# A change to a kernel

A Trainium2 kernel in Tile. Each change is traced through the code before it is run; then its result is given, and at the end why.

## The inputs

From the reference program:

~~~python
D_MODEL = 1024
BATCH = 1
SEQ = 1024
DEPTH = 1
DEC_BATCH = 8
DEC_SEQ = 8
PAST_LEN = 8192
PAGE_SIZE = 128
MIX_WIDTH = D_MODEL
A_GROUPS = 4
A_WIDTH = MIX_WIDTH // 2
A_CH = A_WIDTH // A_GROUPS
CHUNK = 128
R_HEADS = 4
R_WIDTH = MIX_WIDTH - A_WIDTH
R_DK = R_WIDTH // R_HEADS
R_DV = R_WIDTH // R_HEADS
RET_CHUNK = 128
ROPE_BASE = 10000.0
IN_WIDTH = 2 * A_WIDTH + 4 * R_WIDTH
N_MEM = 256
CA_HEADS = 4
CA_DH = D_MODEL // CA_HEADS
PEER_HEADS = 8
PEER_KEYS = 128
PEER_EXPERTS = PEER_KEYS * PEER_KEYS
PEER_TOPK = 16
PEER_DKEY = 256
PEER_DHALF = PEER_DKEY // 2
PEER_BLOCK = 128
ALPHA = (2 * DEPTH) ** 0.25
BETA = (8 * DEPTH) ** -0.25
LN_EPS = 1e-5
kernel_name = 'hybrid_gmlp_retention_peer_step'
_first_inputs = setup_inputs
_narrow_inputs = setup_inputs
~~~

The reference program's inputs, by name, type and shape:

~~~text
x_prompt: float32 [1, 1024, 1024]
x_sample: float32 [8, 8, 1024]
mem_prompt: float32 [1, 256, 1024]
cache_mem_k: float32 [1, 8, 256, 4, 256]
cache_mem_v: float32 [1, 8, 256, 4, 256]
state_ret: float32 [1, 8, 4, 128, 128]
w_in: float32 [1, 1024, 3072]
w_s: float32 [1, 4, 128, 128]
b_s: float32 [1, 4, 128]
gate_ln_g: float32 [1, 4, 128]
gate_ln_b: float32 [1, 4, 128]
ret_gn_g: float32 [1, 4, 128]
ret_gn_b: float32 [1, 4, 128]
w_o: float32 [1, 1024, 1024]
ln1_g: float32 [1, 1024]
ln1_b: float32 [1, 1024]
ca_wq: float32 [1, 1024, 1024]
ca_wk: float32 [1, 1024, 1024]
ca_wv: float32 [1, 1024, 1024]
ca_wo: float32 [1, 1024, 1024]
ln2_g: float32 [1, 1024]
ln2_b: float32 [1, 1024]
peer_wq: float32 [1, 1024, 2048]
peer_subkeys: float32 [1, 8, 2, 128, 128]
peer_u: float32 [1, 16384, 1024]
peer_v: float32 [1, 16384, 1024]
ln3_g: float32 [1, 1024]
ln3_b: float32 [1, 1024]
~~~

## The kernel

This version passes the check below. Parts that the changes do not touch are left out, as marked.

~~~python
from contextlib import ExitStack
import numpy as np
import concourse.bass as bass
import concourse.tile as tile
from concourse import mybir
from concourse._compat import with_exitstack
F32 = mybir.dt.float32
I32 = mybir.dt.int32
U32 = mybir.dt.uint32
AF = mybir.ActivationFunctionType
ALU = mybir.AluOpType
AX = mybir.AxisListType
D = 1024
NT = 8
SMP = 8
KB = 8
QK = 2
ALPHA = 2.0 ** 0.25
EPS = 1e-5
GAM = [1.0 - 2.0 ** (-5.0 - h) for h in range(4)]
BATCHES = [[0], [1, 2], [3, 4], [5, 6], [7, 8]]
NWB = 6
NG = 6
LAG = 4
NFL = 4
NEG = -3.0e38
def rows(t):
    return 64 if t == SMP else 128
C_OFF = {}
def _consts():
    f = np.float32
    i = np.arange(128, dtype=np.float64)
    cols = []
    off = [0]
    def put(name, a):
        a = np.asarray(a, np.float64).astype(f)
        full = np.zeros((128, int(np.prod(a.shape[1:]))), f)
        full[: a.shape[0]] = a.reshape(a.shape[0], -1)
        C_OFF[name] = (off[0], full.shape[1])
        off[0] += full.shape[1]
        cols.append(full)
    put("ident", np.eye(128))
    inv = (f(1.0) / (f(10000.0) ** (np.arange(64, dtype=f) / f(64)))).astype(f)
    pos = np.zeros((9, 128), f)
    for t in range(8):
        pos[t] = np.arange(128) + 128 * t
    pos[8] = 8192 + np.arange(128) % 8
    ang = (pos[:, :, None] * inv[None, None, :]).astype(f)
    global ROT
    ROT = np.ascontiguousarray(np.stack([np.cos(ang), np.sin(ang)], 2).reshape(9, 128, 128).astype(f))
    g = np.array(GAM)
    s = i[:64] % 8
    bb = i[:64] // 8
    put("qd", np.stack([g[None] ** (i[:, None] + 1), np.pad(g[None] ** (s[:, None] + 1), ((0, 64), (0, 0)))], 1))
    put("kd", np.stack([g[None] ** (127 - i[:, None]), np.pad(g[None] ** (7 - s[:, None]), ((0, 64), (0, 0)))], 1))
    m = (i[None, :] >= i[:, None])[:, None, :] * g[None, :, None] ** (-(i[:, None, None] + 1))
    put("mask", m)
    ms = ((s[None, :] >= s[:, None]) & (bb[None, :] == bb[:, None]))[:, None, :] * g[None, :, None] ** (-(s[:, None, None] + 1))
    put("mask_s", ms)
    put("tri", (i[None, :] >= i[:, None]) * 1.0)
    put("tri_s", ((s[None, :] >= s[:, None]) & (bb[None, :] == bb[:, None])) * 1.0)
    put("bm", (bb[:, None] == np.arange(8)[None]) * 1.0)
    put("i16", np.tile(np.arange(16.0)[None], (128, 1)))
    return np.concatenate(cols, 1)
CONST = _consts()
class Weights:
    def __init__(self, nc, pool, seq, src):
        self.nc, self.pool, self.seq, self.src = nc, pool, seq, src
        self.tiles = {}
        self.loaded = 0
        self.done = 0
        self.load()
    def load(self):
        while self.loaded < len(self.seq) and self.loaded < self.done + NWB:
            name, c, q = self.seq[self.loaded]
            w = self.pool.tile([128, QK, 512], F32, name="w", tag="w", bufs=NWB)
            self.nc.sync.dma_start(w, self.src[name][c, q])
            self.tiles[self.loaded] = w
            self.loaded += 1
    def mm(self, i, p, lT, last):
        for k in range(KB):
            u = (KB // QK) * i + k // QK
            self.nc.tensor.matmul(p, lhsT=lT(k), rhs=self.tiles[u][:, k % QK, :], start=k == 0, stop=k == KB - 1)
            if last and k % QK == QK - 1:
                del self.tiles[u]
                self.done += 1
                self.load()
@with_exitstack
def body(ctx: ExitStack, tc: tile.TileContext, a):
    nc = tc.nc
    sb = ctx.enter_context(tc.tile_pool(name="sb", bufs=1))
    ps = ctx.enter_context(tc.tile_pool(name="ps", bufs=1, space=bass.MemoryType.PSUM))
    dr = ctx.enter_context(tc.tile_pool(name="dr", bufs=1, space=bass.MemoryType.DRAM))
    ctx.enter_context(tc.manual_schedule())
    def T(shape, tag, bufs=1, dt=F32):
        return sb.tile(shape, dt, name=tag, tag=tag, bufs=bufs)
    def MM():
        return ps.tile([128, 512], F32, name="mm", tag="mm", bufs=3)
    def SM():
        return ps.tile([128, 512], F32, name="sm", tag="sm", bufs=3)
    def bc(ap1d, n, P=128):
        return bass.AP(tensor=ap1d.tensor, offset=ap1d.offset, ap=[[0, P], [1, n]])
    cst = T([128, CONST.shape[1]], "cst")
    nc.scalar.dma_start(cst, a["const"])
    def C(name, P=128):
        o, n = C_OFF[name]
        return cst[:P, o:o + n]
    ident = C("ident")
    i16 = C("i16")
    qdv = C("qd").rearrange("p (t h) -> p t h", t=2)
    kdv = C("kd").rearrange("p (t h) -> p t h", t=2)
    maskv = C("mask").rearrange("p (h i) -> p h i", h=4)
    maskv_s = C("mask_s").rearrange("p (h i) -> p h i", h=4)
    seq = []
    plan = []
    for bi, batch in enumerate(BATCHES):
        for name, n in (("w_in", 6), ("wk", 2), ("wv", 2), ("w_o", 2), ("wq", 2), ("wo", 2), ("pq", 4)):
            if name in ("wk", "wv") and bi:
# ... lines 119 to 129 left out
    S = T([128, 4, 128], "S")
    gl = T([128, 4, 512], "gl")
    diag = None
    mhalf = T([128, 1], "mhalf")
    nc.vector.memset(mhalf, -0.5)
    def load_small():
        nc.scalar.dma_start(wsT, a["wsT"])
        nc.scalar.dma_start(wsS, a["wsS"])
        nc.scalar.dma_start(bsT, a["bsT"])
        nc.scalar.dma_start(bsS, a["bsS"])
        for j, n in enumerate(("gate_ln_g", "gate_ln_b", "ret_gn_g", "ret_gn_b")):
            nc.scalar.dma_start(gl[:, j, :], bc(a[n], 512))
        nc.vector.tensor_tensor(wsT, wsT, C("tri").unsqueeze(1).to_broadcast([128, 4, 128]), op=ALU.mult)
        nc.vector.tensor_tensor(wsS, wsS, C("tri_s", 64).unsqueeze(1).to_broadcast([64, 4, 64]), op=ALU.mult)
        nc.vector.memset(S, 0.0)
    done = {}
    st = {}
    def stats(src, P, n, tag):
        b = T([128, 2, 6], "bn_" + tag, 2)
        w = min(n, 512)
        for j in range(n // w):
            nc.vector.bn_stats(b[:P, j, :], src[:, j * w:(j + 1) * w])
        mv = T([128, 4], "mv_" + tag, 3)
        nc.vector.bn_aggr(mv[:P, 0:2], b[:P, :n // w, :].rearrange("p a b -> p (a b)"))
        nc.vector.tensor_scalar(mv[:P, 2:3], mv[:P, 1:2], EPS, None, op0=ALU.add)
        nc.gpsimd.tensor_tensor(mv[:P, 2:3], mv[:P, 2:3], mhalf[:P], op=ALU.pow)
        nc.vector.scalar_tensor_tensor(mv[:P, 3:4], mv[:P, 0:1], -1.0, mv[:P, 2:3], op0=ALU.mult, op1=ALU.mult)
        return mv
    def norm(out, src, mv, P):
        nc.scalar.activation(out, src, AF.Identity, bias=mv[:P, 3:4], scale=mv[:P, 2:3])
    def transposes(src, P, n):
        p = SM()
        for j in range(n):
            nc.tensor.transpose(p[:, j * P:(j + 1) * P], src[:P, j * 128:(j + 1) * 128], ident[:P, :P])
        return p
    def post_gate(t, c, p):
        P = rows(t)
# ... lines 167 to 189 left out
    def post_ret(t, h, p):
        P = rows(t)
# ... lines 192 to 211 left out
        nc.scalar.activation(kd, k, AF.Copy, scale=kdv[:P, kind, h:h + 1])
        yield
        tp = SM()
        nc.tensor.transpose(tp[:, 0:P], q, ident[:P, :P])
        nc.tensor.transpose(tp[:, 128:128 + P], k, ident[:P, :P])
        qk = T([128, 2, 128], "g2", 3)
        nc.scalar.activation(qk[:, :, :P], tp[:, :256].rearrange("p (a b) -> p a b", a=2)[:, :, :P], AF.Copy)
        if smp:
            S8 = T([128, 8, 128], "ckv", 3)
            nc.sync.dma_start(S8, a["state"].rearrange("(b h) p e -> h p b e", h=4)[h])
            nc.vector.tensor_copy(st["dg"][:, h % 2, :].rearrange("p (b x) -> p b x", x=72)[:, :, 0:8],
                                  tp[:, :64].rearrange("p (b x) -> p b x", x=8))
            vm = T([128, 8, 128], "ckv", 3)
            nc.vector.tensor_tensor(vm[:64], v.unsqueeze(1).to_broadcast([64, 8, 128]),
                                    C("bm", 64).unsqueeze(2).to_broadcast([64, 8, 128]), op=ALU.mult)
        yield
        ip = SM()
        nc.tensor.matmul(ip[:P, :P], lhsT=qk[:, 1, :P], rhs=qk[:, 0, :P], start=True, stop=True)
        im = T([128, 128], "im", 2)
        nc.vector.tensor_mul(im[:P, :P], ip[:P, :P], (maskv_s if smp else maskv)[:P, h, :])
        yield
        op = SM()
        nc.tensor.matmul(op[:P, :128], lhsT=im[:P, :P], rhs=v, start=True, stop=False)
        if smp:
            for b in range(8):
                nc.tensor.matmul(op[:P, :128], lhsT=st["dg"][:, h % 2, b * 64:b * 64 + 64], rhs=S8[:, b, :],
                                 start=False, stop=b == 7)
            sn = T([128, 8, 128], "ckv", 3)
            for j in range(2):
                kv = SM()
                nc.tensor.matmul(kv, lhsT=kd, rhs=vm[:64, 4 * j:4 * j + 4, :].rearrange("p a b -> p (a b)"),
                                 start=True, stop=True)
                nc.vector.scalar_tensor_tensor(sn[:, 4 * j:4 * j + 4, :].rearrange("p a b -> p (a b)"),
                                               S8[:, 4 * j:4 * j + 4, :].rearrange("p a b -> p (a b)"), GAM[h] ** 8, kv,
                                               op0=ALU.mult, op1=ALU.add)
            nc.scalar.dma_start(a["rs_out"].rearrange("(b h) p e -> h p b e", h=4)[h], sn)
# ... lines 248 to 255 left out
        mv = stats(op[:P, :128], P, 128, "r")
        on = T([128, 128], "on", 2)
# ... lines 258 to 263 left out
    def to_aT(src, t, key):
        P = rows(t)
        aT = T([128, 8, 128], "aT", 3)
        st[key, t] = aT
        for j in range(2):
            p = transposes(src[:, j * 512:(j + 1) * 512], P, 4)
            dst = aT[:, 4 * j:4 * j + 4, :P]
            nc.scalar.activation(dst, p[:, :4 * P].rearrange("p (a b) -> p a b", a=4), AF.Copy)
    def post_cat(t):
        to_aT(st.pop(("cat", t)), t, "catT")
        yield
    def xslice(t):
        return a["xs"] if t == SMP else a["xp"][t * 128:(t + 1) * 128, :]
    def post_res(t, c, p, key, res, which):
        P = rows(t)
# ... lines 279 to 293 left out
        mv = stats(pre[:P], P, 1024, "l")
# ... lines 295 to 298 left out
        if key == "x2":
            x2 = dr.tile([P, 1024], F32, name=f"x2d{t}")
            nc.sync.dma_start(x2, pre[:P])
            done["x2", t] = x2
        else:
            st[key, t] = pre
        yield
        to_aT(pre[:P], t, key + "T")
        yield
    def load_ln(which):
        g = T([128, 2, 1024], "lng", 1)
        for j, n in enumerate("gb"):
            nc.sync.dma_start(g[:, j, :], bc(a[f"ln{which}_{n}"], 1024))
        st["ln", which] = g
    def softmax(sc, P):
# ... lines 314 to 325 left out
    def post_att(t, c, p):
        P = rows(t)
# ... lines 328 to 330 left out
        tp = transposes(qc[:P], P, 4)
# ... lines 332 to 340 left out
        tp = transposes(pr[:P], P, 4)
# ... lines 342 to 347 left out
        for d in range(4):
            for mb in range(2):
                nc.tensor.matmul(cp[:, d * 128:(d + 1) * 128],
                                 lhsT=memv[:, mb, c * 512 + d * 128:c * 512 + (d + 1) * 128],
                                 rhs=pT[:, (d // 2) * 2 + mb, :], start=mb == 0, stop=mb == 1)
        nc.scalar.activation(st["caT", t][:, 4 * c:4 * c + 4, :P], cp[:, :4 * P].rearrange("p (a b) -> p a b", a=4),
                             AF.Copy)
        yield
    def post_att_s(c, p):
        t = SMP
        dg = st["dg"]
        dgv = dg.rearrange("p d (b x) -> p d b x", x=72)[:, :, :, 0:8]
        qc = T([128, 512], "g1", 3)
        nc.scalar.activation(qc[:64], p[:64], AF.Copy, scale=1.0 / 16.0)
        if c == 0:
            st["caT", t] = T([128, 8, 128], "aT", 3)
        tp = transposes(qc[:64], 64, 4)
        qT = T([128, 4, 128], "g2", 3)
        nc.scalar.activation(qT[:, :, :64], tp[:, :256].rearrange("p (a b) -> p a b", a=4), AF.Copy)
        sc = SM()
        for h in range(2):
            nc.vector.tensor_copy(dgv, qT[:, 2 * h:2 * h + 2, :64].rearrange("p d (b x) -> p d b x", x=8))
            for b in range(8):
                kb = T([128, 2, 256], "ckv", 3)
                nc.sync.dma_start(kb, a["ckT"][b, 2 * c + h])
                for j in range(2):
                    nc.tensor.matmul(sc[:64, h * 256:(h + 1) * 256], lhsT=dg[:, j, b * 64:b * 64 + 64], rhs=kb[:, j, :],
                                     start=b == 0 and j == 0, stop=b == 7 and j == 1)
        pr = softmax(sc, 64)
        tp = transposes(pr[:64], 64, 4)
        pT = T([128, 4, 128], "g4", 2)
        nc.scalar.activation(pT[:, :, :64], tp[:, :256].rearrange("p (a b) -> p a b", a=4), AF.Copy)
        cp = SM()
        for h in range(2):
            nc.vector.tensor_copy(dgv, pT[:, 2 * h:2 * h + 2, :64].rearrange("p d (b x) -> p d b x", x=8))
            for b in range(8):
                vb = T([128, 2, 256], "ckv", 3)
                nc.sync.dma_start(vb, a["cv"][b].rearrange("(mb p) d -> p mb d", p=128)[:, :, c * 512 + h * 256:c * 512 + h * 256 + 256])
                for mb in range(2):
                    nc.tensor.matmul(cp[:64, h * 256:(h + 1) * 256], lhsT=dg[:, mb, b * 64:b * 64 + 64], rhs=vb[:, mb, :],
                                     start=b == 0 and mb == 0, stop=b == 7 and mb == 1)
        ca = T([128, 512], "g1", 3)
        nc.scalar.activation(ca[:64], cp[:64], AF.Copy)
        cp = transposes(ca[:64], 64, 4)
        nc.scalar.activation(st["caT", t][:, 4 * c:4 * c + 4, :64], cp[:, :256].rearrange("p (a b) -> p a b", a=4), AF.Copy)
        yield
    def post_peer(t, c, p, sub):
        P = rows(t)
        if c == 0:
            st["eid", t] = T([128, 128], "eid", 2)
            done["gw", t] = T([128, 128], "gw", NFL)
            done["ix", t] = T([128, 128], "ix", NFL, I32)
            done["ixT", t] = T([128, 128], "ixT", NFL, I32)
        q = T([128, 512], "g1", 3)
        nc.scalar.activation(q[:P], p[:P], AF.Copy)
        yield
        tp = transposes(q[:P], P, 4)
        qT = T([128, 4, 128], "g2", 3)
        nc.scalar.activation(qT[:, :, :P], tp[:, :4 * P].rearrange("p (a b) -> p a b", a=4), AF.Copy)
# ... lines 407 to 449 left out
        ij = T([128, 2, 2, 16], "ij", 2)
        siv = sif[:P].rearrange("p (h c) e -> p c h e", c=2)
        for w in range(2):
# ... lines 453 to 456 left out
            for j in range(2):
                nc.vector.tensor_tensor(oh[:P, j], oh[:P, j], siv[:, w, j, :].unsqueeze(1).to_broadcast([P, 16, 16]),
                                        op=ALU.mult)
            nc.vector.tensor_reduce(ij[:P, w], oh[:P], axis=AX.X, op=ALU.add)
        eid = st["eid", t]
        nc.vector.scalar_tensor_tensor(eid[:P, c * 32:(c + 1) * 32].rearrange("p (h e) -> p h e", h=2), ij[:P, 0], 128.0,
                                       ij[:P, 1], op0=ALU.mult, op1=ALU.add)
        nc.vector.tensor_copy(done["ix", t][:P, c * 32:(c + 1) * 32], eid[:P, c * 32:(c + 1) * 32])
        gw = done["gw", t]
        sm = T([128, 4], "smx", 2)
        nc.vector.tensor_scalar(sm[:P, 0:2], fv[:P, :, 0], -1.0, None, op0=ALU.mult)
        for j in range(2):
            nc.scalar.activation(gw[:P, c * 32 + j * 16:c * 32 + j * 16 + 16], fv[:P, j, :], AF.Exp, bias=sm[:P, j:j + 1],
                                 accum_out=sm[:P, 2 + j:3 + j])
        nc.vector.reciprocal(sm[:P, 2:4], sm[:P, 2:4])
        for j in range(2):
            nc.vector.tensor_scalar(gw[:P, c * 32 + j * 16:c * 32 + j * 16 + 16],
                                    gw[:P, c * 32 + j * 16:c * 32 + j * 16 + 16], sm[:P, 2 + j:3 + j], None, op0=ALU.mult)
        done["u", t, c] = True
        yield
        if c == 3:
            tp = SM()
            nc.tensor.transpose(tp[:, :P], eid[:P], ident[:P, :P])
            nc.vector.tensor_copy(done["ixT", t][:, :P], tp[:, :P])
            done["v", t] = True
        yield
    active = []
    def add(t, g):
        active.append((t, g))
        step_all()
    def step_all():
        for e in list(active):
            try:
                next(e[1])
            except StopIteration:
                active.remove(e)
    def drain(t):
        while any(e[0] == t for e in active):
            step_all()
    def post_mem(which, c, mb, p):
        mk = T([128, 512], "g1", 3)
        nc.scalar.activation(mk, p, AF.Copy)
        nc.scalar.dma_start(a["mk_out" if which == "wk" else "mv_out"][mb * 128:(mb + 1) * 128, c * 512:(c + 1) * 512], mk)
        if which == "wv":
            nc.vector.tensor_copy(memv[:, mb, c * 512:(c + 1) * 512], mk)
            yield
            return
        yield
        tp = transposes(mk, 128, 4)
        nc.vector.tensor_copy(memkT[:, 4 * c:4 * c + 4, mb * 128:(mb + 1) * 128], tp.rearrange("p (a b) -> p a b", a=4))
        yield
    W = Weights(nc, sb, seq, a)
    def front():
        memT = [T([128, 8, 128], "ckv", 3) for _ in range(2)]
        for i, (bi, name, c) in enumerate(plan):
            batch = BATCHES[bi]
            if name == "w_in" and c == 0:
                while fin[0] < batch[-1] + 1 - NFL:
                    yield None
                for t in batch:
                    P = rows(t)
                    aT = T([128, 8, 128], "aT", 3)
                    nc.sync.dma_start(aT[:, :, :P], a["xsT"] if t == SMP else a["xpT"][t])
                    st["xT", t] = aT
                    st["cat", t] = T([128, 1024], "nat", 4)
                    st["rot", t] = T([128, 128], "rot", 3)
                    nc.scalar.dma_start(st["rot", t], a["rot"][t])
                if bi == 0:
                    load_small()
                    for mb in range(2):
                        nc.sync.dma_start(memT[mb], a["memT"][mb])
                if SMP in batch:
                    st["dg"] = T([128, 2, 576], "dg")
                    nc.vector.memset(st["dg"], 0.0)
            if name == "pq":
                sub = T([128, 4, 128], "sub", 2)
                nc.sync.dma_start(sub, a["subT"][:, 4 * c:4 * c + 4, :])
            if name == "w_o" and c == 0:
                load_ln(1)
            if name == "wo" and c == 0:
                load_ln(2)
            if name in ("wk", "wv"):
                for mb in range(2):
                    p = MM()
                    W.mm(i, p, lambda k: memT[mb][:, k, :], mb == 1)
                    add("m", post_mem(name, c, mb, p))
                    yield 7.5
                continue
            if name == "wq" and c == 0:
                drain("m")
            for t in batch:
                P = rows(t)
# ... lines 549 to 569 left out
                yield 9.0
        while active:
            step_all()
            yield 3.0
    fin = [0]
    jobs = []
    for t in range(9):
        P = rows(t)
        for k in range(128):
            jobs.append(("u", t, k))
        for r in range(32):
            for c in range(P // 32):
                jobs.append(("v", t, c * 32 + r))
    lng3 = T([128, 2, 1024], "lng3")
    def gathers():
        for j, n in enumerate("gb"):
            nc.sync.dma_start(lng3[:, j, :], bc(a[f"ln3_{n}"], 1024))
        Z = T([128, 16, 64], "Z")
        nc.vector.memset(Z, 0.0)
        bufs = {}
        x2s = {}
        hd = {}
        comb = {}
        wT = {}
        def use(m):
            kind, t, i = jobs[m]
            P = rows(t)
            g = bufs.pop(m)
            if kind == "u":
                if i == 0:
                    hd[t] = T([128, 128], "hd", 1)
                nc.vector.tensor_tensor_reduce(out=g[:P], in0=g[:P], in1=x2s[t][:P], scale=1.0, scalar=0.0, op0=ALU.mult,
                                               op1=ALU.add, accum_out=hd[t][:P, i:i + 1])
                if i == 127:
                    nc.scalar.activation(hd[t][:P], hd[t][:P], AF.Gelu_apprx_tanh)
                    nc.vector.tensor_mul(hd[t][:P], hd[t][:P], done["gw", t][:P])
                    tp = SM()
                    nc.tensor.transpose(tp[:, :P], hd[t][:P], ident[:P, :P])
                    wT[t] = T([128, 128], "wT", 1)
                    nc.vector.tensor_copy(wT[t][:, :P], tp[:, :P])
            else:
                c, r = i // 32, i % 32
                if i == 0:
                    comb[t] = [ps.tile([128, 512], F32, name="cb", tag="cb", bufs=2) for _ in range(2)]
                z = (r % 4) * 4
                if c == 0:
                    nc.vector.tensor_copy(Z[:, z:z + P // 32, 31], wT[t][:, :P].rearrange("p (c r) -> p r c", r=32)[:, r, :])
                for n in range(2):
                    nc.tensor.matmul(comb[t][n][32 * c:32 * c + 32, :], lhsT=Z[:, z + c, 31 - r:63 - r], rhs=g[:, n * 512:(n + 1) * 512],
                                     start=r == 0, stop=r == 31, tile_position=(0, 32 * c))
                if i == P - 1:
                    fin[0] = t + 1
                    y = x2s.pop(t)
                    for n in range(2):
                        nc.vector.scalar_tensor_tensor(y[:P, n * 512:(n + 1) * 512], y[:P, n * 512:(n + 1) * 512], ALPHA,
                                                       comb[t][n][:P], op0=ALU.mult, op1=ALU.add)
                    mv = stats(y[:P], P, 1024, "y")
                    norm(y[:P], y[:P], mv, P)
                    nc.vector.tensor_mul(y[:P], y[:P], lng3[:P, 0, :])
                    nc.vector.tensor_add(y[:P], y[:P], lng3[:P, 1, :])
                    nc.scalar.dma_start(a["ys_out"] if t == SMP else a["yp_out"][t * 128:(t + 1) * 128, :], y[:P])
        for m in range(len(jobs) + LAG):
            if m < len(jobs):
                kind, t, i = jobs[m]
                P = rows(t)
                need = ("u", t, i // 32) if kind == "u" else ("v", t)
                while need not in done:
                    yield None
                if kind == "u" and i == 0:
                    x2s[t] = T([128, 1024], "x2g", 2)
                    nc.sync.dma_start(x2s[t][:P], done["x2", t])
                g = T([128, 1024], "gbuf", NG)
                bufs[m] = g
                if kind == "u":
                    nc.gpsimd.indirect_dma_start(out=g[:P], out_offset=None, in_=a["U"],
                                                 in_offset=bass.IndirectOffsetOnAxis(ap=done["ix", t][:P, i:i + 1], axis=0))
                else:
                    nc.gpsimd.indirect_dma_start(out=g, out_offset=None, in_=a["V"],
                                                 in_offset=bass.IndirectOffsetOnAxis(ap=done["ixT", t][:, i:i + 1], axis=0))
            if m >= LAG:
                use(m - LAG)
            yield 1.5
    clocks = {"f": 0.0, "g": 0.0}
    gens = {"f": front(), "g": gathers()}
    while gens:
        n = min(gens, key=lambda s: clocks[s])
        try:
            d = next(gens[n])
        except StopIteration:
            del gens[n]
# ... lines 660 to 664 left out
def _w(w, n):
    w = w.reshape(KB // QK, QK, 128, n, 512)
    return np.ascontiguousarray(w.transpose(3, 0, 2, 1, 4))
def kernel(**inp):
# ... lines 669 to 673 left out
    A = np.arange(1024).reshape(2, 4, 128)
    R = np.arange(1024, 3072).reshape(4, 4, 128)
    cols = np.concatenate([np.concatenate([A[0, 2 * c], A[0, 2 * c + 1], A[1, 2 * c], A[1, 2 * c + 1]]) for c in range(2)]
                          + [R[:, h].reshape(-1) for h in range(4)])
    ins = {
# ... lines 679 to 690 left out
        "wsS": np.tile(x["w_s"][0][:, :8, :8], (1, 8, 8)).transpose(2, 0, 1),
        "bsT": x["b_s"][0].T,
        "bsS": np.tile(x["b_s"][0][:, :8], (1, 8)).T,
        "subT": x["peer_subkeys"][0].reshape(16, 128, 128).transpose(2, 0, 1),
        "U": x["peer_u"][0],
        "V": x["peer_v"][0],
    }
    for n in ("gate_ln_g", "gate_ln_b", "ret_gn_g", "ret_gn_b", "ln1_g", "ln1_b", "ln2_g", "ln2_b", "ln3_g", "ln3_b"):
        ins[n] = x[n].reshape(-1)
    for n, s, k in (("w_o", "w_o", 2), ("wq", "ca_wq", 2), ("wk", "ca_wk", 2), ("wv", "ca_wv", 2), ("wo", "ca_wo", 2),
                    ("pq", "peer_wq", 4)):
# ... lines 702 to 706 left out
    for n, v in ins.items():
        v = np.ascontiguousarray(v)
        arrays[f"in_{n}_dram"] = v
        args[n] = nc.dram_tensor(f"in_{n}_dram", v.shape, mybir.dt.from_np(v.dtype), kind="ExternalInput").ap()
    for n, s in outs.items():
        args[n] = nc.dram_tensor(f"{n}_dram", s, F32, kind="ExternalOutput").ap()
# ... lines 713 to 720 left out
~~~

## The check

Each version is built for the chip and then run in the instruction-level simulator with its race detector on. The run must end, and the outputs must be finite and agree with the reference within bounds. A version can fail by a data race, a semaphore race, a deadlock, NaN or inf, wrong values, a read of memory that it has not written, or a refusal by the build. The simulator fills memory that was never written with NaN and refuses most reads of bytes that still belong to an earlier tile. Tile gives a tile its slot at its first write; tiles of one tag take their slots in the order in which the code first writes them, while other ready work may be reordered; a deadlock over slots is found when the kernel is built.

## Change 1, to the kernel above

~~~diff
--- before.py
+++ after.py
@@ -5,6 +5,7 @@
 from concourse import mybir
 from concourse._compat import with_exitstack
 F32 = mybir.dt.float32
+F32R = mybir.dt.float32r
 I32 = mybir.dt.int32
 U32 = mybir.dt.uint32
 AF = mybir.ActivationFunctionType
@@ -18,11 +19,15 @@
 ALPHA = 2.0 ** 0.25
 EPS = 1e-5
 GAM = [1.0 - 2.0 ** (-5.0 - h) for h in range(4)]
-BATCHES = [[0], [1, 2], [3, 4], [5, 6], [7, 8]]
-NWB = 6
+BATCHES = [[0], [1, 2], [3, 8], [4, 5], [6, 7]]
+NWB = 5
 NG = 6
-LAG = 4
-NFL = 4
+LAG = 3
+NFL = 5
+GT = [0, 1, 2, 3, 8]
+DT = [4, 5, 6, 7]
+FB = 2
+COST_G = 2.2
 NEG = -3.0e38
 def rows(t):
     return 64 if t == SMP else 128
@@ -60,6 +65,7 @@
     put("tri", (i[None, :] >= i[:, None]) * 1.0)
     put("tri_s", ((s[None, :] >= s[:, None]) & (bb[None, :] == bb[:, None])) * 1.0)
     put("bm", (bb[:, None] == np.arange(8)[None]) * 1.0)
+    put("iota", np.tile(np.arange(128.0)[None], (128, 1)))
     put("i16", np.tile(np.arange(16.0)[None], (128, 1)))
     return np.concatenate(cols, 1)
 CONST = _consts()
@@ -88,25 +94,33 @@
 @with_exitstack
 def body(ctx: ExitStack, tc: tile.TileContext, a):
     nc = tc.nc
-    sb = ctx.enter_context(tc.tile_pool(name="sb", bufs=1))
-    ps = ctx.enter_context(tc.tile_pool(name="ps", bufs=1, space=bass.MemoryType.PSUM))
+    pg = ctx.enter_context(tc.tile_pool(name="pg", bufs=1))
+    pc = ctx.enter_context(tc.tile_pool(name="pc", bufs=1, space=bass.MemoryType.PSUM))
     dr = ctx.enter_context(tc.tile_pool(name="dr", bufs=1, space=bass.MemoryType.DRAM))
     ctx.enter_context(tc.manual_schedule())
+    fctx = ExitStack()
+    sb = fctx.enter_context(tc.tile_pool(name="sb", bufs=1))
+    ps = fctx.enter_context(tc.tile_pool(name="ps", bufs=1, space=bass.MemoryType.PSUM))
     def T(shape, tag, bufs=1, dt=F32):
         return sb.tile(shape, dt, name=tag, tag=tag, bufs=bufs)
+    def TG(shape, tag, bufs=1, dt=F32):
+        return pg.tile(shape, dt, name=tag, tag=tag, bufs=bufs)
     def MM():
         return ps.tile([128, 512], F32, name="mm", tag="mm", bufs=3)
     def SM():
         return ps.tile([128, 512], F32, name="sm", tag="sm", bufs=3)
     def bc(ap1d, n, P=128):
         return bass.AP(tensor=ap1d.tensor, offset=ap1d.offset, ap=[[0, P], [1, n]])
-    cst = T([128, CONST.shape[1]], "cst")
+    cst = TG([128, CONST.shape[1]], "cst")
     nc.scalar.dma_start(cst, a["const"])
     def C(name, P=128):
         o, n = C_OFF[name]
         return cst[:P, o:o + n]
     ident = C("ident")
     i16 = C("i16")
+    iota = C("iota")
+    gsc = dr.tile([16, 128, 128, 32], F32, name="gsc")
+    x2Td = {t: dr.tile([128, 8, 128], F32, name=f"x2T{t}") for t in DT}
     qdv = C("qd").rearrange("p (t h) -> p t h", t=2)
     kdv = C("kd").rearrange("p (t h) -> p t h", t=2)
     maskv = C("mask").rearrange("p (h i) -> p h i", h=4)
@@ -130,7 +144,7 @@
     S = T([128, 4, 128], "S")
     gl = T([128, 4, 512], "gl")
     diag = None
-    mhalf = T([128, 1], "mhalf")
+    mhalf = TG([128, 1], "mhalf")
     nc.vector.memset(mhalf, -0.5)
     def load_small():
         nc.scalar.dma_start(wsT, a["wsT"])
@@ -145,11 +159,11 @@
     done = {}
     st = {}
     def stats(src, P, n, tag):
-        b = T([128, 2, 6], "bn_" + tag, 2)
+        b = TG([128, 2, 6], "bn_" + tag, 2)
         w = min(n, 512)
         for j in range(n // w):
             nc.vector.bn_stats(b[:P, j, :], src[:, j * w:(j + 1) * w])
-        mv = T([128, 4], "mv_" + tag, 3)
+        mv = TG([128, 4], "mv_" + tag, 3)
         nc.vector.bn_aggr(mv[:P, 0:2], b[:P, :n // w, :].rearrange("p a b -> p (a b)"))
         nc.vector.tensor_scalar(mv[:P, 2:3], mv[:P, 1:2], EPS, None, op0=ALU.add)
         nc.gpsimd.tensor_tensor(mv[:P, 2:3], mv[:P, 2:3], mhalf[:P], op=ALU.pow)
@@ -217,11 +231,13 @@
         qk = T([128, 2, 128], "g2", 3)
         nc.scalar.activation(qk[:, :, :P], tp[:, :256].rearrange("p (a b) -> p a b", a=2)[:, :, :P], AF.Copy)
         if smp:
-            S8 = T([128, 8, 128], "ckv", 3)
+            big = T([128, 4096], "big")
+            S8, vm, sn = (big[:, j * 1024:(j + 1) * 1024].rearrange("p (b e) -> p b e", b=8) for j in range(3))
+            dg = big[:, 3072:3648]
+            nc.vector.memset(dg, 0.0)
             nc.sync.dma_start(S8, a["state"].rearrange("(b h) p e -> h p b e", h=4)[h])
-            nc.vector.tensor_copy(st["dg"][:, h % 2, :].rearrange("p (b x) -> p b x", x=72)[:, :, 0:8],
+            nc.vector.tensor_copy(dg.rearrange("p (b x) -> p b x", x=72)[:, :, 0:8],
                                   tp[:, :64].rearrange("p (b x) -> p b x", x=8))
-            vm = T([128, 8, 128], "ckv", 3)
             nc.vector.tensor_tensor(vm[:64], v.unsqueeze(1).to_broadcast([64, 8, 128]),
                                     C("bm", 64).unsqueeze(2).to_broadcast([64, 8, 128]), op=ALU.mult)
         yield
@@ -234,9 +250,8 @@
         nc.tensor.matmul(op[:P, :128], lhsT=im[:P, :P], rhs=v, start=True, stop=False)
         if smp:
             for b in range(8):
-                nc.tensor.matmul(op[:P, :128], lhsT=st["dg"][:, h % 2, b * 64:b * 64 + 64], rhs=S8[:, b, :],
+                nc.tensor.matmul(op[:P, :128], lhsT=dg[:, b * 64:b * 64 + 64], rhs=S8[:, b, :],
                                  start=False, stop=b == 7)
-            sn = T([128, 8, 128], "ckv", 3)
             for j in range(2):
                 kv = SM()
                 nc.tensor.matmul(kv, lhsT=kd, rhs=vm[:64, 4 * j:4 * j + 4, :].rearrange("p a b -> p (a b)"),
@@ -304,6 +319,8 @@
             st[key, t] = pre
         yield
         to_aT(pre[:P], t, key + "T")
+        if key == "x2" and t in DT:
+            nc.sync.dma_start(x2Td[t], st["x2T", t])
         yield
     def load_ln(which):
         g = T([128, 2, 1024], "lng", 1)
@@ -355,7 +372,10 @@
         yield
     def post_att_s(c, p):
         t = SMP
-        dg = st["dg"]
+        big = T([128, 4096], "big")
+        ring = [big[:, j * 512:(j + 1) * 512].rearrange("p (a b) -> p a b", a=2) for j in range(5)]
+        dg = big[:, 2560:3712].rearrange("p (d x) -> p d x", d=2)
+        nc.vector.memset(dg, 0.0)
         dgv = dg.rearrange("p d (b x) -> p d b x", x=72)[:, :, :, 0:8]
         qc = T([128, 512], "g1", 3)
         nc.scalar.activation(qc[:64], p[:64], AF.Copy, scale=1.0 / 16.0)
@@ -368,7 +388,7 @@
         for h in range(2):
             nc.vector.tensor_copy(dgv, qT[:, 2 * h:2 * h + 2, :64].rearrange("p d (b x) -> p d b x", x=8))
             for b in range(8):
-                kb = T([128, 2, 256], "ckv", 3)
+                kb = ring[(8 * h + b) % 5]
                 nc.sync.dma_start(kb, a["ckT"][b, 2 * c + h])
                 for j in range(2):
                     nc.tensor.matmul(sc[:64, h * 256:(h + 1) * 256], lhsT=dg[:, j, b * 64:b * 64 + 64], rhs=kb[:, j, :],
@@ -381,7 +401,7 @@
         for h in range(2):
             nc.vector.tensor_copy(dgv, pT[:, 2 * h:2 * h + 2, :64].rearrange("p d (b x) -> p d b x", x=8))
             for b in range(8):
-                vb = T([128, 2, 256], "ckv", 3)
+                vb = ring[(16 + 8 * h + b) % 5]
                 nc.sync.dma_start(vb, a["cv"][b].rearrange("(mb p) d -> p mb d", p=128)[:, :, c * 512 + h * 256:c * 512 + h * 256 + 256])
                 for mb in range(2):
                     nc.tensor.matmul(cp[:64, h * 256:(h + 1) * 256], lhsT=dg[:, mb, b * 64:b * 64 + 64], rhs=vb[:, mb, :],
@@ -393,11 +413,15 @@
         yield
     def post_peer(t, c, p, sub):
         P = rows(t)
+        dn = t in DT
         if c == 0:
-            st["eid", t] = T([128, 128], "eid", 2)
-            done["gw", t] = T([128, 128], "gw", NFL)
-            done["ix", t] = T([128, 128], "ix", NFL, I32)
-            done["ixT", t] = T([128, 128], "ixT", NFL, I32)
+            st["eid", t] = T([128, 2, 128], "eid", 2)
+            if dn:
+                done["gw", t] = T([128, 128], "gwd", 2)
+            else:
+                done["gw", t] = TG([128, 128], "gw", NFL)
+                done["ix", t] = TG([128, 128], "ix", NFL, I32)
+                done["ixT", t] = TG([128, 128], "ixT", NFL, I32)
         q = T([128, 512], "g1", 3)
         nc.scalar.activation(q[:P], p[:P], AF.Copy)
         yield
@@ -459,9 +483,12 @@
                                         op=ALU.mult)
             nc.vector.tensor_reduce(ij[:P, w], oh[:P], axis=AX.X, op=ALU.add)
         eid = st["eid", t]
-        nc.vector.scalar_tensor_tensor(eid[:P, c * 32:(c + 1) * 32].rearrange("p (h e) -> p h e", h=2), ij[:P, 0], 128.0,
-                                       ij[:P, 1], op0=ALU.mult, op1=ALU.add)
-        nc.vector.tensor_copy(done["ix", t][:P, c * 32:(c + 1) * 32], eid[:P, c * 32:(c + 1) * 32])
+        if dn:
+            nc.vector.tensor_copy(eid[:, :, c * 32:(c + 1) * 32].rearrange("p c (h e) -> p c h e", h=2), ij)
+        else:
+            nc.vector.scalar_tensor_tensor(eid[:P, 0, c * 32:(c + 1) * 32].rearrange("p (h e) -> p h e", h=2), ij[:P, 0],
+                                           128.0, ij[:P, 1], op0=ALU.mult, op1=ALU.add)
+            nc.vector.tensor_copy(done["ix", t][:P, c * 32:(c + 1) * 32], eid[:P, 0, c * 32:(c + 1) * 32])
         gw = done["gw", t]
         sm = T([128, 4], "smx", 2)
         nc.vector.tensor_scalar(sm[:P, 0:2], fv[:P, :, 0], -1.0, None, op0=ALU.mult)
@@ -474,9 +501,38 @@
                                     gw[:P, c * 32 + j * 16:c * 32 + j * 16 + 16], sm[:P, 2 + j:3 + j], None, op0=ALU.mult)
         done["u", t, c] = True
         yield
-        if c == 3:
+        if c == 3 and dn:
             tp = SM()
-            nc.tensor.transpose(tp[:, :P], eid[:P], ident[:P, :P])
+            for j, src in enumerate((eid[:, 0, :], eid[:, 1, :], gw)):
+                nc.tensor.transpose(tp[:, j * 128:(j + 1) * 128], src, ident)
+            kt = T([128, 3, 128], "kt", 2)
+            nc.scalar.activation(kt, tp[:, :384].rearrange("p (a b) -> p a b", a=3), AF.Copy)
+            yield
+            n = DT.index(t)
+            while st.get("gsl"):
+                yield
+            st["gsl"] = True
+            for q in range(4):
+                gs = T([128, 128, 32], "big")
+                for tt in range(0, 32, 4):
+                    g4 = SM()
+                    for r in range(4):
+                        tok = q * 32 + tt + r
+                        oh = T([128, 2, 128], "ohd", 4)
+                        nc.vector.tensor_scalar(oh[:, 0, :], iota, kt[:, 1, tok:tok + 1], None, op0=ALU.is_equal)
+                        nc.vector.tensor_scalar(oh[:, 1, :], iota, kt[:, 0, tok:tok + 1], kt[:, 2, tok:tok + 1],
+                                                op0=ALU.is_equal, op1=ALU.mult)
+                        nc.tensor.matmul(g4[:, r * 128:(r + 1) * 128], lhsT=oh[:, 0, :], rhs=oh[:, 1, :], start=True,
+                                         stop=True)
+                    nc.scalar.activation(gs[:, :, tt:tt + 4].rearrange("p i t -> p t i"),
+                                         g4.rearrange("p (t i) -> p t i", t=4), AF.Copy)
+                    if tt % 8 == 4:
+                        yield
+                nc.sync.dma_start(gsc[4 * n + q], gs)
+            st["gsl"] = False
+        elif c == 3:
+            tp = SM()
+            nc.tensor.transpose(tp[:, :P], eid[:P, 0, :], ident[:P, :P])
             nc.vector.tensor_copy(done["ixT", t][:, :P], tp[:, :P])
             done["v", t] = True
         yield
@@ -507,11 +563,11 @@
         yield
     W = Weights(nc, sb, seq, a)
     def front():
-        memT = [T([128, 8, 128], "ckv", 3) for _ in range(2)]
+        memT = T([128, 2, 8, 128], "big")
         for i, (bi, name, c) in enumerate(plan):
             batch = BATCHES[bi]
             if name == "w_in" and c == 0:
-                while fin[0] < batch[-1] + 1 - NFL:
+                while fin[0] + NFL < sum(1 for x in GT if x <= batch[-1]):
                     yield None
                 for t in batch:
                     P = rows(t)
@@ -523,11 +579,7 @@
                     nc.scalar.dma_start(st["rot", t], a["rot"][t])
                 if bi == 0:
                     load_small()
-                    for mb in range(2):
-                        nc.sync.dma_start(memT[mb], a["memT"][mb])
-                if SMP in batch:
-                    st["dg"] = T([128, 2, 576], "dg")
-                    nc.vector.memset(st["dg"], 0.0)
+                    nc.sync.dma_start(memT, a["memT"].rearrange("m p k t -> p m k t"))
             if name == "pq":
                 sub = T([128, 4, 128], "sub", 2)
                 nc.sync.dma_start(sub, a["subT"][:, 4 * c:4 * c + 4, :])
@@ -538,7 +590,7 @@
             if name in ("wk", "wv"):
                 for mb in range(2):
                     p = MM()
-                    W.mm(i, p, lambda k: memT[mb][:, k, :], mb == 1)
+                    W.mm(i, p, lambda k: memT[:, mb, k, :], mb == 1)
                     add("m", post_mem(name, c, mb, p))
                     yield 7.5
                 continue
@@ -573,61 +625,178 @@
             yield 3.0
     fin = [0]
     jobs = []
-    for t in range(9):
+    for t in GT:
         P = rows(t)
         for k in range(128):
             jobs.append(("u", t, k))
         for r in range(32):
             for c in range(P // 32):
                 jobs.append(("v", t, c * 32 + r))
-    lng3 = T([128, 2, 1024], "lng3")
+    def finish(y, t, lg, lb):
+        P = rows(t)
+        mv = stats(y[:P], P, 1024, "y")
+        norm(y[:P], y[:P], mv, P)
+        nc.vector.tensor_mul(y[:P], y[:P], lg[:P])
+        nc.vector.tensor_add(y[:P], y[:P], lb[:P])
+        nc.scalar.dma_start(a["ys_out"] if t == SMP else a["yp_out"][t * 128:(t + 1) * 128, :], y[:P])
+    def dense():
+        ctx2 = ctx.enter_context(ExitStack())
+        pd = ctx2.enter_context(tc.tile_pool(name="pd", bufs=1))
+        pp = ctx2.enter_context(tc.tile_pool(name="pp", bufs=1, space=bass.MemoryType.PSUM))
+        def TD(shape, tag, bufs=1, dt=F32):
+            return pd.tile(shape, dt, name=tag, tag=tag, bufs=bufs)
+        def split(hi, lo, raw):
+            nc.scalar.activation(hi, raw, AF.Copy)
+            nc.vector.tensor_tensor(lo, raw, hi.bitcast(F32), op=ALU.subtract)
+        nd = len(DT)
+        NB = 128
+        xh = TD([128, 8, nd * 128], "xh", 1, F32R)
+        xl = TD([128, 8, nd * 128], "xl", 1, F32R)
+        raw, Uw, Vw, Gb = {}, {}, {}, {}
+        NR = 2
+        def load_u(i):
+            if i < NB:
+                raw["u", i] = TD([128, 8, 128], "ur", NR)
+                nc.sync.dma_start(raw["u", i], a["Ud"][i])
+        def load_v(i):
+            if i < NB:
+                raw["v", i] = TD([128, 1024], "vr", NR)
+                nc.sync.dma_start(raw["v", i], a["V"][i * 128:(i + 1) * 128, :])
+        def load_g(q):
+            if q < NB // 4:
+                Gb[q] = TD([128, 16, 4, 32], "G", 2)
+                nc.sync.dma_start(Gb[q].rearrange("p g i t -> p g (i t)"),
+                                  gsc[:, :, 4 * q:4 * q + 4, :].rearrange("g p i t -> p g (i t)"))
+        def split_u(i):
+            if i < NB:
+                h, l = TD([128, 8, 128], "uh", 2, F32R), TD([128, 8, 128], "ul", 2, F32R)
+                split(h, l, raw.pop(("u", i)))
+                Uw[i] = (h, l)
+                load_u(i + NR)
+        def split_v(i):
+            if i < NB:
+                h, l = TD([128, 1024], "vh", FB + 1, F32R), TD([128, 1024], "vl", FB + 1, F32R)
+                split(h, l, raw.pop(("v", i)))
+                Vw[i] = (h, l)
+                load_v(i + NR)
+        lg, lb = TD([128, 1024], "lg"), TD([128, 1024], "lb")
+        nc.sync.dma_start(lg, bc(a["ln3_g"], 1024))
+        nc.sync.dma_start(lb, bc(a["ln3_b"], 1024))
+        acc = []
+        for n, t in enumerate(DT):
+            r = TD([128, 1024], "vr", NR)
+            r3 = r.rearrange("p (k t) -> p k t", k=8)
+            nc.sync.dma_start(r3, x2Td[t])
+            split(xh[:, :, n * 128:(n + 1) * 128], xl[:, :, n * 128:(n + 1) * 128], r3)
+            y = TD([128, 1024], "acc", nd)
+            nc.sync.dma_start(y, done["x2", t])
+            acc.append(y)
+        for i in range(NR):
+            load_u(i)
+            load_v(i)
+        load_g(0)
+        load_g(1)
+        split_u(0)
+        split_u(1)
+        A = {}
+        def do_h(i):
+            h, l = Uw.pop(i)
+            p = pp.tile([128, nd * 128], F32, name="h", tag="h", bufs=2)
+            for k in range(8):
+                for j, (w, x) in enumerate(((h, xh), (h, xl), (l, xh))):
+                    nc.tensor.matmul(p, lhsT=w[:, k, :], rhs=x[:, k, :], start=k == 0 and j == 0, stop=k == 7 and j == 2)
+            ga = TD([128, nd * 128], "ga", 2)
+            nc.scalar.activation(ga, p, AF.Gelu_apprx_tanh)
+            nc.vector.tensor_tensor(ga.rearrange("p (g t) -> p g t", t=32), ga.rearrange("p (g t) -> p g t", t=32),
+                                    Gb[i // 4][:, :, i % 4, :], op=ALU.mult)
+            ah, al = TD([128, nd * 128], "ah", 2 * FB, F32R), TD([128, nd * 128], "al", 2 * FB, F32R)
+            split(ah, al, ga)
+            A[i] = (ah, al)
+            if i % 4 == 3:
+                del Gb[i // 4]
+                load_g(i // 4 + 2)
+        for i in range(FB):
+            do_h(i)
+            split_u(i + 2)
+            split_v(i)
+            yield 5.5
+        for f in range(NB // FB):
+            for i in range((f + 1) * FB, (f + 2) * FB):
+                if i < NB:
+                    do_h(i)
+                    split_u(i + 2)
+                    yield 5.5
+            for n, t in enumerate(DT):
+                o = [pp.tile([128, 512], F32, name="o", tag="o", bufs=4) for _ in range(2)]
+                for b in range(FB):
+                    i = f * FB + b
+                    for ia, iv in ((0, 0), (0, 1), (1, 0)):
+                        for j in range(2):
+                            nc.tensor.matmul(o[j], lhsT=A[i][ia][:, n * 128:(n + 1) * 128],
+                                             rhs=Vw[i][iv][:, j * 512:(j + 1) * 512],
+                                             start=b == 0 and ia + iv == 0, stop=b == FB - 1 and ia == 1)
+                for j in range(2):
+                    y = acc[n][:, j * 512:(j + 1) * 512]
+                    nc.vector.scalar_tensor_tensor(y, y, ALPHA if f == 0 else 1.0, o[j], op0=ALU.mult, op1=ALU.add)
+                if f == NB // FB - 1:
+                    finish(acc[n], t, lg, lb)
+                if n == nd - 1:
+                    for b in range(FB):
+                        del A[f * FB + b], Vw[f * FB + b]
+                        split_v((f + 1) * FB + b)
+                yield 2.8
+    def main():
+        yield from front()
+        fctx.close()
+        yield from dense()
     def gathers():
-        for j, n in enumerate("gb"):
-            nc.sync.dma_start(lng3[:, j, :], bc(a[f"ln3_{n}"], 1024))
-        Z = T([128, 16, 64], "Z")
+        Z = TG([128, 16, 64], "Z")
         nc.vector.memset(Z, 0.0)
         bufs = {}
         x2s = {}
         hd = {}
         comb = {}
         wT = {}
+        fl = {}
         def use(m):
             kind, t, i = jobs[m]
             P = rows(t)
             g = bufs.pop(m)
             if kind == "u":
                 if i == 0:
-                    hd[t] = T([128, 128], "hd", 1)
+                    hd[t] = TG([128, 128], "hd", 1)
                 nc.vector.tensor_tensor_reduce(out=g[:P], in0=g[:P], in1=x2s[t][:P], scale=1.0, scalar=0.0, op0=ALU.mult,
                                                op1=ALU.add, accum_out=hd[t][:P, i:i + 1])
                 if i == 127:
                     nc.scalar.activation(hd[t][:P], hd[t][:P], AF.Gelu_apprx_tanh)
                     nc.vector.tensor_mul(hd[t][:P], hd[t][:P], done["gw", t][:P])
-                    tp = SM()
+                    tp = pc.tile([128, 512], F32, name="cb", tag="cb", bufs=2)
                     nc.tensor.transpose(tp[:, :P], hd[t][:P], ident[:P, :P])
-                    wT[t] = T([128, 128], "wT", 1)
+                    wT[t] = TG([128, 128], "wT", 1)
                     nc.vector.tensor_copy(wT[t][:, :P], tp[:, :P])
             else:
                 c, r = i // 32, i % 32
                 if i == 0:
-                    comb[t] = [ps.tile([128, 512], F32, name="cb", tag="cb", bufs=2) for _ in range(2)]
+                    comb[t] = [pc.tile([128, 512], F32, name="cb", tag="cb", bufs=2) for _ in range(2)]
                 z = (r % 4) * 4
                 if c == 0:
                     nc.vector.tensor_copy(Z[:, z:z + P // 32, 31], wT[t][:, :P].rearrange("p (c r) -> p r c", r=32)[:, r, :])
                 for n in range(2):
                     nc.tensor.matmul(comb[t][n][32 * c:32 * c + 32, :], lhsT=Z[:, z + c, 31 - r:63 - r], rhs=g[:, n * 512:(n + 1) * 512],
                                      start=r == 0, stop=r == 31, tile_position=(0, 32 * c))
+                if i == P - 16:
+                    fl[t] = TG([128, 1024], "fy")
+                    nc.sync.dma_start(fl[t][:P], done["x2", t])
                 if i == P - 1:
-                    fin[0] = t + 1
-                    y = x2s.pop(t)
+                    fin[0] += 1
+                    y = fl.pop(t)
+                    lg, lb = TG([128, 1024], "gbuf", NG), TG([128, 1024], "gbuf", NG)
+                    nc.sync.dma_start(lg, bc(a["ln3_g"], 1024))
+                    nc.sync.dma_start(lb, bc(a["ln3_b"], 1024))
                     for n in range(2):
                         nc.vector.scalar_tensor_tensor(y[:P, n * 512:(n + 1) * 512], y[:P, n * 512:(n + 1) * 512], ALPHA,
                                                        comb[t][n][:P], op0=ALU.mult, op1=ALU.add)
-                    mv = stats(y[:P], P, 1024, "y")
-                    norm(y[:P], y[:P], mv, P)
-                    nc.vector.tensor_mul(y[:P], y[:P], lng3[:P, 0, :])
-                    nc.vector.tensor_add(y[:P], y[:P], lng3[:P, 1, :])
-                    nc.scalar.dma_start(a["ys_out"] if t == SMP else a["yp_out"][t * 128:(t + 1) * 128, :], y[:P])
+                    finish(y, t, lg, lb)
         for m in range(len(jobs) + LAG):
             if m < len(jobs):
                 kind, t, i = jobs[m]
@@ -636,9 +805,9 @@
                 while need not in done:
                     yield None
                 if kind == "u" and i == 0:
-                    x2s[t] = T([128, 1024], "x2g", 2)
+                    x2s[t] = TG([128, 1024], "x2g", 1)
                     nc.sync.dma_start(x2s[t][:P], done["x2", t])
-                g = T([128, 1024], "gbuf", NG)
+                g = TG([128, 1024], "gbuf", NG)
                 bufs[m] = g
                 if kind == "u":
                     nc.gpsimd.indirect_dma_start(out=g[:P], out_offset=None, in_=a["U"],
@@ -648,9 +817,9 @@
                                                  in_offset=bass.IndirectOffsetOnAxis(ap=done["ixT", t][:, i:i + 1], axis=0))
             if m >= LAG:
                 use(m - LAG)
-            yield 1.5
+            yield COST_G
     clocks = {"f": 0.0, "g": 0.0}
-    gens = {"f": front(), "g": gathers()}
+    gens = {"f": main(), "g": gathers()}
     while gens:
         n = min(gens, key=lambda s: clocks[s])
         try:
@@ -694,6 +863,7 @@
         "subT": x["peer_subkeys"][0].reshape(16, 128, 128).transpose(2, 0, 1),
         "U": x["peer_u"][0],
         "V": x["peer_v"][0],
+        "Ud": x["peer_u"][0].reshape(128, 128, 8, 128).transpose(0, 3, 2, 1),
     }
     for n in ("gate_ln_g", "gate_ln_b", "ret_gn_g", "ret_gn_b", "ln1_g", "ln1_b", "ln2_g", "ln2_b", "ln3_g", "ln3_b"):
         ins[n] = x[n].reshape(-1)
~~~

### Trace

1. Hunks, in order.
- Constants: F32R, BATCHES `[3, 8]`, NWB 5, LAG 3, NFL 5, GT/DT split; `iota` column block.
- Pools: `pg`/`pc` stay open; `sb`/`ps` move to `fctx`; DRAM `gsc`, `x2Td`; `cst`, `mhalf` and the stats tiles move to `pg`.
- `post_ret`, `post_att_s`, `memT`: tag `big` (one slot) replaces `ckv` and `st["dg"]`.
- `post_res`: store to `x2Td`.
- `post_peer`: for DT tiles, `eid` [128,2,128], `gwd`, `kt`, `ohd`, gate matrix `gs` in `big`, store to `gsc`.
- `front`: new `fin` guard.
- `dense()`: tiles 4–7 through pools `pd`, `pp`, float32r splits.
- `gathers`: GT only, `fy`, `cb` transpose, LN rows through `gbuf`.
- Host: `Ud`.

2. PSUM banks. Front: `cb` 2 + `mm` 3 + `sm` 3 = 8. Dense: `cb` 2 + `h` 2 + `o` 4 = 8. `h` is 512 fp32, one bank. Full but legal.

3. Front SBUF. Some tags are unseen, so the difference from the passing kernel is counted. Saved: `w` 4096, `dg` 4608, `x2g` 4096, `lng3` 8192. Added: `big` 16384 for `ckv` 12288 (+4096), `eid` +1024, `gwd` +1024, `kt` +3072, `ohd` +4096, `iota` +512, three NFL tags +1536, `fy` +4096. That is 19456 added against 20992 saved, 1536 bytes fewer. No overflow arises.

4. Dense SBUF. xh+xl 32768, ur+vr 16384, G 16384, uh+ul 16384, vh+vl 24576, lg+lb 8192, acc 16384, ga 4096, ah+al 16384: 151552 bytes. `pg`: cst 1256 columns = 5024, gw/ix/ixT 7680, Z 4096, hd+wT 1024, fy 4096, x2g 4096, gbuf 24576, small ones about 1 KiB: near 51.5 KB. The total is near 203 KB; the Trainium skill puts usable space at about 208 KiB (212992 bytes). It fits.

5. Does `big` with one slot deadlock between heads of the sample tile? Head h takes it in one step (`nc.vector.memset(dg, 0.0)`), and its last use, the store of `sn`, comes two yields later. The batch [3, 8] gives two `add` calls per head if each chunk adds one generator per tile (the call lines are left out), so head h+1 reaches its memset in the same `step_all` round as head h's last stage. `for e in list(active)` runs the older one first, so the old tile's reads precede the new write in the code. `memT` ends with wk/wv in batch 0, and `post_att_s` runs all its `big` work with no yield until its end.

6. Does `gs` collide? Tile 4 sets `st["gsl"]` and the others yield. Each q makes a new `big`, fully filled and stored before the next. A pass has 16 yields, so if tile 4 writes `kt` at round R, it uses it in R+1..R+16 and unlocks at R+17; tile 5 then runs its 16 rounds, R+17..R+32. `kt` has two slots. Tiles 6 and 7 come at least 16 chunks × 2 = 32 rounds later, at R+32 and R+33 at the earliest. Tile 6 takes tile 4's slot; tile 7 follows tile 5's last read at R+32. Drains only add rounds to the older generators. Narrow, but it closes.

7. Are the `dg` bytes clean? Post_ret: `big[:, 3072:3648]` is zeroed, then the diagonal written; slices of 64 at b*64 end at 512. S8, vm, sn occupy 0–3071, disjoint. Post_att_s: ring 5 × 512 = 2560, dg to 3712, within 4096. Each h overwrites the same diagonal cells. The ring views belong to one tile, so a DMA into ring[0] at b=5 is ordered behind the matmuls that read b=0 by the access history.

8. Gate layout. `eid[:, 0]` is i and `eid[:, 1]` is j, since the old form was `ij[0]*128 + ij[1]`. `kt[:, 1, tok]` makes the lhsT one-hot and `kt[:, 0]` with weight `kt[:, 2]` the rhs, so PSUM holds [j, i]. `gs` is [j, i, token], stored at `gsc[4*n+q]`. Dense loads `gsc[:, :, 4q:4q+4, :]` as [j, g, i, t]; g*32+t is the column n*128+token of `ga`. Correct. The four matmuls per bank each start and stop with one pass, so clearing the bits harms no open sum.

9. Dense contraction. `Ud[i]` is [d, k, j]; `x2Td` is [d, k, token]; out is [j, token], with V rows i*128+j: consistent. hi = rounded, lo = raw − hi, three products: the dropped lo·lo is tiny. ALPHA only at f == 0; `acc` starts as x2.

10. Dense slots. `vr`: four x2T tiles through two slots, each split before the third is written. `uh`: `do_h(i)` pops i before `split_u(i+2)`. `ah` has 4: f=0 holds A[0..3]; A[4] at f=1 takes A[0]'s, read at f=0. `vh` has 3: `split_v` runs after all n have read the pair. G: `load_g(i//4+2)` follows the last read at i%4==3. At the end, the `i < NB` guards stop loads at 127, and f=63 makes no `do_h`.

11. Pool change. `fctx.close()` follows `front`, which drains `active`. Does `gathers` still touch `sb`? It uses `cst`, `mhalf`, `gw`, `ix`, `ixT`, Z, gbuf, stats: all TG; its transpose is now in `pc`. GT tiles alone have TG `gw`. Nothing in `sb` is read later. The slots reused by `pd` follow earlier code, and Tile orders reuse by released tiles.

12. Gathers. `i == P - 16` is c=3, r=16 (i=112), or 48 for the sample tile; it occurs before `i == P - 1`. `gbuf` with LAG 3: at use(m-3) the sequence is m-5..m, then lg, lb; they take the slots of m-5 and m-4, both used. The gather m+3 needs m-1, used at m+2; m+4 needs m, used at m+3. No cycle. `cb`: the transpose, then two accumulators; the second waits for the copy to `wT`, earlier in the code. `x2g` with one slot: the next u phase follows a whole v phase.

13. The `fin` guard: batch [3, 8] counts 5 GT tiles, and `fin[0] + 5 < 5` is false; it never blocks. `gw` has five slots for five tiles.

14. Operands: GpSimd touches no PSUM; fp32r matmul outputs are fp32 PSUM; `tensor_scalar` with two [P,1] fp32 scalars share a dtype; plain DMAs keep dtypes. `x2Td` and `gsc` reads follow tracked writes of DRAM tiles.

15. No fault stands. The riskiest accesses are single-slot `big` and two-slot `kt` across interleaved generators; step order in `for e in list(active)` and the `gsl` lock close them. Remaining doubt lies in the left-out lines and builder acceptance of the float32r and mid-run pool close. Forecast: it passes.

Verdict before the run: it passes the check (chance of passing: 73 in 100).

### Result

The version passed the check.

## Why change 1 passed

A near version deadlocked:

~~~text
DeadlockException: Deadlock detected!
Tile gbuf_6620 (needed by I-6623, InstDMACopy from kernel.py::806) is waiting for a slot of tag 'gbuf' (without tag= or offset=, a tile's tag is its name) of pool 'pg' (bufs=6); all of that tag's slots are held by gbuf_6100, gbuf_6101, gbuf_6102, gbuf_6488, gbuf_6495, gbuf_6614.
Tile w_6984 (needed by I-6985, InstDMACopy from kernel.py::83) is waiting for a slot of tag 'w' (without tag= or offset=, a tile's tag is its name) of pool 'sb' (bufs=6); all of that tag's slots are held by w_6512, w_6516, w_6772, w_6776, w_6780, w_6784.
If the tiles on a line above must be live at the same time, raise bufs= for their tag or give some of them another tag.
[cut]
~~~

From that version to this one:

~~~diff
--- before.py
+++ after.py
@@ -21,7 +21,7 @@
 GAM = [1.0 - 2.0 ** (-5.0 - h) for h in range(4)]
 BATCHES = [[0], [1, 2], [3, 8], [4, 5], [6, 7]]
-NWB = 6
+NWB = 5
 NG = 6
-LAG = 4
+LAG = 3
 NFL = 5
 GT = [0, 1, 2, 3, 8]
@@ -510,4 +510,7 @@
             yield
             n = DT.index(t)
+            while st.get("gsl"):
+                yield
+            st["gsl"] = True
             for q in range(4):
                 gs = T([128, 128, 32], "big")
@@ -524,6 +527,8 @@
                     nc.scalar.activation(gs[:, :, tt:tt + 4].rearrange("p i t -> p t i"),
                                          g4.rearrange("p (t i) -> p t i", t=4), AF.Copy)
-                    yield
+                    if tt % 8 == 4:
+                        yield
                 nc.sync.dma_start(gsc[4 * n + q], gs)
+            st["gsl"] = False
         elif c == 3:
             tp = SM()
@@ -780,11 +785,13 @@
                     nc.tensor.matmul(comb[t][n][32 * c:32 * c + 32, :], lhsT=Z[:, z + c, 31 - r:63 - r], rhs=g[:, n * 512:(n + 1) * 512],
                                      start=r == 0, stop=r == 31, tile_position=(0, 32 * c))
-                if i == P - 1 - LAG:
-                    fl[t] = [TG([128, 1024], "gbuf", NG) for _ in range(3)]
-                    for d, src in zip(fl[t], (done["x2", t], bc(a["ln3_g"], 1024), bc(a["ln3_b"], 1024))):
-                        nc.sync.dma_start(d[:P] if d is fl[t][0] else d, src)
+                if i == P - 16:
+                    fl[t] = TG([128, 1024], "fy")
+                    nc.sync.dma_start(fl[t][:P], done["x2", t])
                 if i == P - 1:
                     fin[0] += 1
-                    y, lg, lb = fl.pop(t)
+                    y = fl.pop(t)
+                    lg, lb = TG([128, 1024], "gbuf", NG), TG([128, 1024], "gbuf", NG)
+                    nc.sync.dma_start(lg, bc(a["ln3_g"], 1024))
+                    nc.sync.dma_start(lb, bc(a["ln3_b"], 1024))
                     for n in range(2):
                         nc.vector.scalar_tensor_tensor(y[:P, n * 512:(n + 1) * 512], y[:P, n * 512:(n + 1) * 512], ALPHA,
~~~

The easiest place to break is a tile's end in `gathers`, where LayerNorm buffers share the six `gbuf` slots with gathered rows.

The near version took three `gbuf` tiles at `i == P - 1 - LAG`. For P = 128 that is i = 123 (c = 3, r = 27), sixteen jobs before the last, leaving three slots. With LAG 4, four gathers of the next tile precede `use` of the last job. Three of them can take slots. The fourth waits for a LayerNorm buffer or for an earlier gather's `use`. Both come later, and `stats` needs `nc.gpsimd.tensor_tensor(... op=ALU.pow)`, which stands behind that gather on the same in-order queue.

The message fits: `gbuf_6100`, `gbuf_6101`, `gbuf_6102`, then three later holders, with `gbuf_6620` waiting. It does not name the pow, so that link is likely. The `w` wait is likely a consequence.

Here `fl[t] = TG([128, 1024], "fy")` keeps the early buffer out of `gbuf`. `lg` and `lb` are taken only at `i == P - 1`, after the next tile's third gather. Three unread gathers plus two buffers fill five of six slots. No gather ahead of the pow waits for `lg` or `lb`. Two rules decide this: slots go in write order, as the check states, and under `tc.manual_schedule()` GpSimd issues its instructions in the order in which the kernel wrote them, so one that waits for a slot holds up everything written after it on GpSimd.

The trace in hindsight. Step 12 decided it: it counted the `gbuf` slots and closed them through LAG 3. It did not mention the pow on GpSimd, whose place behind the gathers is likely what made the near version's wait circular. Step 15 ranked `big` and `kt` as riskiest, while the near run failed on `gbuf`.

The sums of 19456, 20992 and 151552 bytes, 1256 columns and 16 yields all recount.

Steps 5 and 6 rest on left-out `add` calls. The result settles, for this check only, the doubt about the float32r operands and the mid-run pool close; it says nothing about the chip.

To carry over. When a change takes extra tiles from a ring tag that in-flight gathers share, count the unread gathers issued before those tiles are released, and check whether the release needs an instruction queued behind a gather that waits for a slot.
